# A change to a kernel

A Trainium2 kernel in raw Bass. Each change is traced through the code before it is run; then its result is given, and at the end why.

## The inputs

From the reference program:

~~~python
D_MODEL = 1024
BATCH = 1
SEQ = 512
DEPTH = 2
GRID_W = 64
CTX_LEN = 256
N_MOD = 9
D_FF = 2816
MACARON = 0.5
A_HEADS = 8
QK_NOPE = 64
QK_ROPE = 32
V_DIM = 64
Q_RANK = 384
KV_RANK = 256
A_WIDTH = A_HEADS * V_DIM
ATTN_SCALE = 1.0 / math.sqrt(QK_NOPE + QK_ROPE)
ROPE_BASE = 10000.0
Q_BLOCK = 128
CHUNK = 128
B_GROUPS = 4
B_GROUP_CH = 128
B_WIDTH = B_GROUPS * B_GROUP_CH
OFF_KV = Q_RANK
OFF_KR = Q_RANK + KV_RANK
OFF_B = OFF_KR + QK_ROPE
IN_E = OFF_B + 2 * B_WIDTH
CONV_W = 31
LN_EPS = 1e-5
RMS_EPS = 1e-6
ALPHA = (2 * DEPTH) ** 0.25
BETA = (8 * DEPTH) ** -0.25
N_EVEN = (DEPTH + 1) // 2
N_ODD = DEPTH // 2
_first_inputs = first_inputs
_narrow_inputs = first_inputs
DEPTH_2 = 1
GLA_HEADS = 4
GLA_DK = 128
GLA_DV = 128
GLA_RANK = 16
GLA_TAU = 16.0
GLA_CHUNK = 16
DIL_PATTERNS = ((128, 1), (512, 4), (2048, 16))
DIL_GROUPS = 3
DIL_HEADS = 4
DIL_DH = 128
DIL_BLOCK = 128
N_GROUPS = 4
EXPERTS_PER_GROUP = 8
N_EXPERTS = N_GROUPS * EXPERTS_PER_GROUP
TOP_K = 2
def setup_inputs(seed=0):
    out = dict(first_inputs(seed))
    for name, value in second_inputs(seed + 1).items():
        if name != "x":
            out[name + "_2"] = value
    return out
def setup_inputs(seed=0):
    import zlib
    import numpy as np
    out = dict(_drawn_inputs(seed))
    spreads = {}
    factors = {'gla_out_norm_g_2': 3.579,
     'dil_q_norm_g_2': 8.0,
     'dil_k_norm_g_2': 8.0,
     'b_branch_gate_2': 8.0,
     'b_router_group_2': 6.793,
     'b_router_expert_2': 6.36,
     'norm2_g_2': 2.827}
    for name, (base, spread) in spreads.items():
        noise = np.random.default_rng([zlib.crc32(name.encode()), seed]).standard_normal(out[name].shape)
        drawn = base * np.exp(spread * noise) if base else spread * noise
        out[name] = jnp.asarray(drawn.astype(out[name].dtype))
    for name, factor in factors.items():
        out[name] = (out[name] * factor).astype(out[name].dtype)
    return out
~~~

## The kernel

This version passes the check below. Parts that the changes do not touch are left out, as marked.

~~~python
import math
from contextlib import ExitStack
import concourse.bass as bass
from concourse import mybir
P = 128
ACT = mybir.ActivationFunctionType
ALU = mybir.AluOpType
AXX = mybir.AxisListType.X
F32 = mybir.dt.float32
F32R = mybir.dt.float32r
U32 = mybir.dt.uint32
I32 = mybir.dt.int32
D = 1024
KD = D // P
# ... lines 15 to 19 left out
KF = FF // P
FG = 8
FGS, FREST = KF // FG, KF % FG
# ... lines 23 to 38 left out
EXPERTS = 32
EG = 8
NG = 4
# ... lines 42 to 47 stand in the diff
           ("dil_k_norm_g_2", 3), ("b_branch_gate_2", 16), ("norm2_g_2", 8)]
COLUMN = {}
# ... lines 50 to 56 left out
    def sem(self, name):
        s = self.nc.alloc_semaphore(name)
        self.stage_sems.append(s)
        return s
# ... lines 61 to 64 left out
class Extra:
    def __init__(self, layer, first, count, conds, early=False):
        self.layer, self.first, self.count, self.conds, self.early = layer, first, count, conds, early
FIRST_MOD = 12
MOD_IN_F00 = Extra(0, FIRST_MOD, 8, 2)
MOD_IN_F01 = Extra(1, 0, 4, 1, early=True)
MOD_IN_F10 = Extra(1, 12, 8, 1, early=True)
CH = FG + 4
def extras_of(n, extra):
    if extra is None:
        return [0] * (n + 4)
    steps = n if extra.early and n < FG else n + 3
    each, more = divmod(extra.count, steps)
    return [each + (c < more) for c in range(steps)] + [0] * (n + 4 - steps)
# ... lines 79 to 86 left out
class WeightRing:
    def __init__(self, ring, landed):
        self.ring, self.landed = ring, landed
        self.sections, self.total, self.issued, self.taken, self.entered = [], 0, 0, 0, 0
        self.used = {}
# ... lines 92 to 94 left out
    def _load(self, sp, n, i, r):
        base, per, _, _, source = self.sections[n]
# ... lines 97 to 100 left out
        elif base + per * i + r >= SLOTS:
            before = base + per * i + r - SLOTS
# ... lines 103 to 110 left out
        for n, (base, per, bodies, tail, _) in enumerate(self.sections):
# ... lines 112 to 133 left out
        base, per, bodies, tail, _ = self.sections[self.entered - 1]
# ... lines 135 to 155 left out
def span(at, n):
    return slice(at, at + n) if isinstance(at, int) else bass.ds(at, n)
def sweep(w, cols=256):
# ... lines 159 to 179 left out
    def ffn_plan(l, s, extra=None):
# ... lines 181 to 196 left out
        w.plan(FGS, 0, group(0, FG), per=len(group_loads(FG, extra)))
        w.plan(0, len(group_loads(FREST, extra)), group(FGS, FREST), per=2 * len(group_loads(FG, extra)))
# ... lines 199 to 214 left out
        at = (1 - r % 2) * D + (r // 2) * 256 + i * 512
# ... lines 216 to 241 left out
    for idx in range(first, last):
        x = mod[:, 0:conds, 8 * idx:8 * idx + 8]
        if idx in (1, 4, 7):
            link(dve.tensor_scalar(x, x, 1.0, None, ALU.add))
        if idx in (2, 8):
            link(dve.tensor_scalar(x, x, 0.5, None, ALU.mult))
def load_and_modulate(k, chosen, gate_rows):
    nc, a, W = k.nc, k.a, k.weights
    NT = T0 // P
    with ExitStack() as st:
        sb = lambda n, shape, dt=F32: st.enter_context(nc.sbuf_tensor(n, shape, dt))
# ... lines 253 to 256 left out
        sem = lambda n: k.sem(f"ld_{n}")
        s_x = [sem(f"tokens{i}") for i in range(NT // 2)]
# ... lines 259 to 267 stand in the diff
        cols = half(6)[:, 0:144].rearrange("p (m w) -> p m w", w=2)
        turned = lambda j: half((4, 5, 7)[j % 3])
        FIRST = ("c", "c_ctx")
        COLUMNS = {KD + 1: (0, 6), KD + 2: (6, 11), KD + 3: (11, 16)}
        def x_part(j):
            t, h = divmod(j, 2)
            return k.X[:, 4 * h:4 * h + 4, t * P:(t + 1) * P], turned(j).rearrange("p (a b) -> p a b", a=4)
        @block.sync
        def _(sp):
            for name in FIRST:
                sp.dma_start(vec[COLUMN[name]:COLUMN[name] + KD, 0, :], k.flat[name]).then_inc(s_first, 16)
            sp.dma_start(k.ident[:], a["k_ident"]).then_inc(s_con, 16)
# ... lines 280 to 283 left out
        def _(pool):
            pool.memset(k.ones[:], 1.0).then_inc(s_clear, 1)
# ... lines 286 to 289 left out
            for name, count in VECTORS:
                if name in FIRST:
                    continue
                done = 0
                while done < count:
                    row = COLUMN[name] + done
                    m = min(P - row % P, count - done)
                    pool.dma_start(vec[row % P:row % P + m, row // P, :], k.flat[name][done:done + m, :]).then_inc(s_vec, 16)
# ... lines 298 to 303 stand in the diff
                return pe.transpose(half(6)[:, at:at + P], vec[:, c, :], k.ident[:])
            def turn_tokens(j):
# ... lines 306 to 308 left out
                if j >= 3:
                    pe.wait_ge((s_xa, s_xd)[(j - 3) % 2], (j - 3) // 2 + 1)
                for c in range(4):
                    ins = pe.transpose(turned(j)[:, c * P:(c + 1) * P], rows[:, t, (4 * h + c) * P:(4 * h + c + 1) * P], k.ident[:])
                ins.then_inc(s_xt, 1)
            def product(n):
                for piece in range(2):
# ... lines 316 to 321 left out
                    ins.then_inc(s_done, 1)
            pe.wait_ge(s_con, 16)
            pe.wait_ge(s_first, 32)
            pe.transpose(half(6)[:, 512 - 2 * KD:512], vec[0:2 * KD, 0, :], k.ident[0:2 * KD, 0:2 * KD]).then_inc(s_vt, 1)
# ... lines 326 to 328 left out
            for n in range(FIRST_MOD):
# ... lines 330 to 341 left out
                if n == KD - 1:
                    pe.wait_ge(s_xa, NT)
                    pe.wait_ge(s_xd, NT)
                if n == KD + 1:
                    pe.wait_ge(s_row, 4)
                    pe.wait_ge(s_vc, 2)
                if n in COLUMNS:
                    for m in range(*COLUMNS[n]):
# ... lines 350 to 355 stand in the diff
                raw = W.take(act)
                for at in (0, 1024):
                    if n >= 2:
                        act.wait_ge(s_done, 2 * n - 3 + at // 1024)
                    act.activation(w_hi[:, n % 2, at:at + 1024], raw[:, at:at + 1024], ACT.Copy).then_inc(s_hi, 1)
# ... lines 361 to 363 left out
            act.wait_ge(s_pad, 1)
            act.activation(cond4[:, :, 0:2], k.cond[:].rearrange("p w k -> p k w"), ACT.Copy).then_inc(s_chi, 1)
            for j in range(0, 2 * NT, 2):
                act.wait_ge(s_xt, j + 1)
                act.activation(*x_part(j), ACT.Copy).then_inc(s_xa, 1)
            for n in range(FIRST_MOD):
                chunk_hi(n)
                if n == KD:
                    act.wait_ge(s_done, 2 * KD)
                    for r in (0, 2):
                        act.activation(mrows[:, 512 * r:512 * r + 512], half(r), ACT.Copy).then_inc(s_row, 1)
            act.wait_ge(s_done, 2 * FIRST_MOD)
            act.activation(gate_rows[:, 0:512], half(4), ACT.Copy).then_inc(s_gate, 1)
            act.wait_ge(s_gate, 1)
        @block.vector
        def _(dve):
# ... lines 380 to 398 left out
            for c in range(FIRST_MOD):
# ... lines 400 to 403 left out
                if c == KD:
                    dve.wait_ge(s_done, 2 * KD)
                    for r in (1, 3):
                        dve.tensor_copy(mrows[:, 512 * r:512 * r + 512], half(r)).then_inc(s_row, 1)
                    dve.wait_ge(s_vt, 3)
                    dve.tensor_copy(k.col[:, 512:COL_TILES * P], half(6)[:, 0:COL_TILES * P - 512]).then_inc(s_vc, 1)
            dve.wait_ge(s_cols, len(COLUMNS))
            dve.wait_ge(s_vc, 2)
            finish_modulation(dve, link, k.mod[0], cols, k.b_mod(0), 0, 2, 2)
            dve.wait_ge(s_done, 2 * FIRST_MOD)
            link(dve.tensor_copy(gate_rows[:, 512:1024], half(5)))
def idle_products(k, pe, bank, n):
    for _ in range(n):
        pe.matmul(bank[:, 0:P], k.ident[:], k.ones[:], start=True, stop=True)
def unread(k):
    return k.PS[2][:, 7 * P:]
def split_product(pe, bank, w_hi, w_lo, x_hi, x_lo, halves, start, stop):
    passes = ((w_hi, x_hi), (w_hi, x_lo), (w_lo, x_hi))
    for n, (w, x) in enumerate(passes):
        for at, width in halves:
# ... lines 424 to 429 stand in the diff
    halves = [(0, 512)] + ([(512, T - 512)] if T > 512 else [])
    mod = k.mod[l]
    per = len(group_loads(FG, extra))
    assert per % SLOTS == 0 and FREST >= 4
    with ExitStack() as st:
        sb = lambda n, shape, dt: st.enter_context(nc.sbuf_tensor(f"{name}_{n}", shape, dt))
# ... lines 436 to 439 left out
        sem = lambda n: k.sem(f"{name}_{n}")
        s_hi, s_lo, s_mod, s_xhi, s_xlo, s_tile, s_silu, s_mul, s_fhi, s_flo, s_scaled, s_add = (
# ... lines 442 to 444 left out
        s_acc, s_col, s_ch, s_sum = sem("modulation_sums"), sem("modulation_columns"), sem("chain"), sem("x_sum")
# ... lines 446 to 453 stand in the diff
        CREDIT = 2
# ... lines 455 to 471 left out
        def _(pe):
            def group(i, n):
                for c in range(n + 4):
# ... lines 475 to 479 left out
                    def free(b):
# ... lines 481 to 488 left out
                        elif f >= 2:
                            pe.wait_ge(s_mul, i * FG + (f - 1))
# ... lines 491 to 493 left out
                    if c == 1 and gate:
                        pe.wait_ge(s_gate, 1)
# ... lines 496 to 507 left out
                    else:
                        for b in range(2):
                            free(b)
# ... lines 511 to 531 stand in the diff
                    ins = pe.matmul(cols[:, 8 * (idx + 2) + m, :], rows[0:34, m * P:(m + 1) * P], chosen[0:34, :], start=True, stop=True)
                ins.then_inc(s_gcol, 1)
            idle_products(k, pe, G[0], 6)
# ... lines 535 to 540 stand in the diff
                rows = KD if c < n or c >= CH else n
                raw = W.take_in_loop(act, i, 2 + group_loads(n, extra).index(("ffn", c)) if c > 1 or i else c, per)
                act.activation(w_hi[:, c % 2, 0:rows * 256], raw[:, 0:rows * 256], ACT.Copy).then_inc(s_hi, 1)
            def group(i, n, last=False):
                for c in range(n + 4):
                    if c < n:
                        for b in range(2):
# ... lines 548 to 553 left out
                            else:
                                act.wait_ge(s_mul, i * FG + (f + 1))
# ... lines 556 to 575 left out
        def _(dve):
# ... lines 577 to 582 left out
            def group(i, n, last=False):
                for c in range(n + 4):
                    for b in range(2):
# ... lines 586 to 595 left out
                        elif c % 2:
                            dve.wait_ge(s_silu, i * FG + (f + 1))
                            dve.wait_ge(s_tile, i * (2 * CH) + (2 * c + b + 1))
                            dve.tensor_tensor(tmp[:, b, :], tmp[:, b, :], U[b][:, 0:T], ALU.mult).then_inc(s_mul, 1)
                            dve.wait_ge(s_fhi, i * FG + (f + 1))
                            dve.tensor_tensor(f_lo[:, f, :], tmp[:, b, :], f_hi[:, f, :].bitcast(F32), ALU.subtract).then_inc(s_flo, 1)
                    before = sum(extras_of(n, extra)[:c])
                    for q in range(before, before + extras_of(n, extra)[c]):
                        modulation(i, n, q)
                    if not last or c + 2 < n + 4:
                        chunk_lo(i, c + 2, n)
# ... lines 607 to 623 stand in the diff
                    dve.tensor_tensor(k.X[:, kk, 0:T], k.X[:, kk, 0:T], k.rstd[:, 0:T], ALU.mult).then_inc(s_nrm, 1)
            def modulated(kk):
# ... lines 626 to 646 left out
            if gate:
                dve.wait_ge(s_gcol, 1)
                finish_modulation(dve, lambda ins: chained(dve, s_ch, n, ins), mod, cols, k.b_mod(l), idx + 2, idx + 3, conds)
                dve.sem_inc(s_gate, 1)
            chunk_lo(0, 1, FG)
            dve.wait_ge(s_scaled, 1)
            with dve.Fori(0, FGS) as i:
# ... lines 654 to 660 stand in the diff
STEPS = dict(added=KD, summed=KD - 1, mean=1, centred=KD, squared=KD, acc=KD - 1, var=1, rs=1, root=2, scaled=KD, hi=KD, lo=KD, tiles=KD)
class Ledger:
    def __init__(self, k):
        self.sem = {n: [k.sem(f"norm_{n}{u}") for u in range(2)] for n in STEPS}
        self.chain, self.cols, self.rescaled, self.kept = (k.sem(f"norm_{n}") for n in ("chain", "columns", "rescaled", "kept"))
        self.done = {n: 0 for n in STEPS}
        self.norms, self.n_kept, self.n = 0, 0, [0]
class Boundary:
    def __init__(self, k, st, name, ledger, columns, bufs, operand, keeps=True, **changed):
        sb = lambda n: st.enter_context(k.nc.sbuf_tensor(f"{name}_{n}", [P, KD], F32))
        self.k, self.ledger, self.gain, self.shift, self.source = k, ledger, *columns, k.X
        self.h_hi, self.h_lo = operand
        self.R, self.ssq, self.sq, self.z = bufs
        self.A, self.B, self.AG, self.AB = (sb(n) for n in ("scale", "shift", "alpha_gain", "alpha_shift"))
        self.base = dict(ledger.done)
        for n, count in STEPS.items():
            ledger.done[n] += changed.get(n, count)
        ledger.norms += 1
        self.idle = dict(mean=0, var=0, lo=(0, 0))
        self.nth = ledger.norms
        self.kept_before = ledger.n_kept
        ledger.n_kept += KD if keeps else 0
# ... lines 683 to 693 left out
    def sums(self, u):
# ... lines 695 to 741 left out
        self.inc(dve.tensor_tensor(self.ssq, self.sq[:, 0, :] if kk == 1 else self.ssq, self.sq[:, kk, :], ALU.add), "acc", u)
# ... lines 743 to 759 left out
        at = self.half(u)
# ... lines 761 to 786 left out
class Modulated(Boundary):
    def __init__(self, k, st, name, ledger, l, idx, ln, bufs, operand, bias=None):
        super().__init__(k, st, name, ledger, [k.col[:, COLUMN[n] + ln:COLUMN[n] + ln + KD] for n in ("ln_g", "ln_b")], bufs, operand)
        self.mod, self.idx, self.bias = k.mod[l], idx, bias
    def columns(self, dve):
        link = lambda ins: chained(dve, self.ledger.chain, self.ledger.n, ins)
        j = 24 * self.idx
        shift, scale = self.mod[:, 0, j:j + 8], self.mod[:, 0, j + 8:j + 16]
        dve.tensor_tensor(self.A[:], self.gain, scale, ALU.mult)
        link(dve.tensor_tensor(self.B[:], self.shift, scale, ALU.mult))
        dve.tensor_tensor(self.B[:], self.B[:], shift, ALU.add)
        dve.tensor_scalar(self.AG[:], self.gain, ALPHA, None, ALU.mult)
        link(dve.tensor_scalar(self.AB[:], self.shift, ALPHA, None, ALU.mult))
        if self.bias is not None:
            link(dve.tensor_tensor(self.k.cond2[:], self.bias, self.mod[:, 0, j + 16:j + 24], ALU.mult))
            link(dve.tensor_tensor(self.AB[:], self.AB[:], self.k.cond2[:], ALU.add))
        dve.sem_inc(self.ledger.cols, 1)
class Activated(Boundary):
    def __init__(self, k, st, name, ledger, columns, bufs, operand):
        super().__init__(k, st, name, ledger, columns, bufs, operand, keeps=False, added=0, tiles=0)
        self.source = self.finished = None
# ... lines 808 to 826 left out
    def columns(self, dve):
        dve.sem_inc(self.ledger.cols, 1)
# ... lines 829 to 840 left out
        at = self.half(u)
        self.inc(dve.tensor_tensor(self.h_lo[:, kk, at], self.z[:, kk % 4, :], self.h_hi[:, kk, at].bitcast(F32), ALU.subtract), "lo", u)
class Twice(Boundary):
    def __init__(self, k, st, name, ledger, columns, second_gain, bufs, operand):
        super().__init__(k, st, name, ledger, columns, bufs, operand, squared=2 * KD, var=2, rs=2, root=4, scaled=2 * KD)
        self.second_gain = second_gain
    def columns(self, dve):
        dve.sem_inc(self.ledger.cols, 1)
# ... lines 849 to 882 left out
        at = self.half(u)
# ... lines 884 to 893 left out
class Opening:
    def region(self, w, c):
        return w[:, SLOT * (c % 2):SLOT * (c % 2) + SLOT]
    def pe_head(self, pe, nb, during):
        k = self.k
        for u in range(2):
            for c in range(2):
# ... lines 901 to 906 left out
                for kk in range(KD):
                    nb.wait(pe, "lo", kk + 1, u)
                    for b in range(2):
                        bank = k.PS[2 * c + b][:, 512 * u:512 * u + HALF]
                        ins = split_product(pe, bank, hi[:, kk, b * P:(b + 1) * P], lo[:, kk, b * P:(b + 1) * P],
                                            self.h_hi[:, kk, at], self.h_lo[:, kk, at], [(0, HALF)], kk == 0, kk == KD - 1)
                        if u and kk == KD - 1:
# ... lines 914 to 920 stand in the diff
        self.A = extra.count if extra else 0
        assert self.per % SLOTS == 0
        sem = lambda n: k.sem(f"{name}_{n}")
        (self.s_hi, self.s_lo, self.s_mod, self.s_xhi, self.s_xlo, self.s_tile, self.s_silu, self.s_mul, self.s_fhi, self.s_flo, self.s_scaled,
         self.s_add) = (sem("weights_hi"), sem("weights_lo"), sem("modulated"), sem("h_hi"), sem("h_lo"), sem("tiles"), sem("silu"),
                        sem("product"), sem("hidden_hi"), sem("hidden_lo"), sem("scaled"), sem("added"))
        self.s_nrm, self.s_xn, self.s_acc, self.s_col, self.s_ch, self.s_sum = (
# ... lines 928 to 933 stand in the diff
        return 2 + group_loads(n, self.extra).index(("ffn", c)) if c > 1 or not isinstance(i, int) or i else c
# ... lines 935 to 943 left out
    def sync(self, sp):
        def used(first, n):
            def of_load(i, r):
                what, at = group_loads(n, self.extra)[r]
                if what == "mod":
                    return self.s_acc, (i + first) * (self.A * KD) + (at + 1) * KD
# ... lines 950 to 973 stand in the diff
        pe.wait_ge(self.s_lo, i * CH + (c + 1))
# ... lines 975 to 978 left out
        def free(b):
# ... lines 980 to 987 left out
            elif f >= 2:
                pe.wait_ge(self.s_mul, i * FG + (f - 1))
# ... lines 990 to 1004 left out
        else:
            for b in range(2):
                free(b)
# ... lines 1008 to 1014 stand in the diff
    def pe_tail(self, pe, nb, during):
        pe.wait_ge(self.s_silu, FGS * FG + FREST)
        for u in range(2):
            for j, t in enumerate(ORDER[u]):
                pe.wait_ge(self.s_lo, FGS * CH + (FREST + t + 1))
                hi, lo = (wide(self.tail_region(w, t), 256, FREST) for w in (self.w_hi, self.w_lo))
                for b in range(2):
# ... lines 1022 to 1025 left out
                    for kk in range(FREST):
                        if u == 0 and x == 0:
                            pe.wait_ge(self.s_flo, FGS * FG + (kk + 1))
# ... lines 1029 to 1033 left out
    def act_hi(self, act, i, c, n):
        rows = KD if c < n or c >= CH else n
        raw = self.raw(act, i, c, n)
        act.activation(self.region(self.w_hi, c)[:, 0:rows * 256], raw[:, 0:rows * 256], ACT.Copy).then_inc(self.s_hi, 1)
# ... lines 1038 to 1083 left out
    def dve_gate(self, dve, i, c, halves=False):
        k = self.k
        for b in range(2):
# ... lines 1087 to 1091 left out
            dve.tensor_tensor(cut, cut, U, ALU.mult).then_inc(self.s_mul, 1)
# ... lines 1093 to 1103 left out
    def dve_modulation(self, dve, i, n, c):
        before = sum(extras_of(n, self.extra)[:c])
        for q in range(before, before + extras_of(n, self.extra)[c]):
# ... lines 1107 to 1115 stand in the diff
                else:
# ... lines 1117 to 1122 stand in the diff
                self.dve_lo(dve, i, 2, n)
                self.dve_modulation(dve, i, n, 0)
# ... lines 1125 to 1135 left out
                if c == n - 1:
                    return
# ... lines 1138 to 1144 stand in the diff
def by_bank(bank):
    return bank[:].rearrange("p (u t) -> p u t", u=2)[:, :, 0:HALF]
def split_halves(x):
    return x.rearrange("p (u t) -> p u t", u=2)
class Projection:
    def __init__(self, k, st, name, source, bufs, base):
        self.k, self.source, self.base = k, source, base
        self.x_hi, self.x_lo, self.w_hi, self.w_lo = bufs
        sem = lambda n: k.sem(f"{name}_{n}")
        self.s_xhi, self.s_xlo, self.s_hi, self.s_lo = sem("x_hi"), sem("x_lo"), sem("weights_hi"), sem("weights_lo")
        self.loads = 4
# ... lines 1156 to 1217 left out
class Convolution(Opening):
    def __init__(self, k, st, name, bufs, base, Y, out, tmp, diag):
        self.k, self.base, self.Y, self.out, self.tmp, self.diag = k, base, Y, out, tmp, diag
        self.h_hi, self.h_lo, self.w_hi, self.w_lo = bufs
        sem = lambda n: k.sem(f"{name}_{n}")
        self.s_hi, self.s_lo, self.s_tile, self.s_gate, self.s_value, self.s_edges = (
            sem("weights_hi"), sem("weights_lo"), sem("tiles"), sem("gates"), sem("values"), sem("edges"))
        self.s_diag, self.s_tap, self.s_acc, self.s_out = sem("diagonals"), sem("taps"), sem("sums"), sem("convolved")
        self.loads = 8
        self.bias, self.wdw, self.bdw = (norm_columns(k, n) for n in ("o_b_pw1", "o_w_dw", "o_b_dw"))
        self.n_acc = 0
        self.first_diag = [sum(ON_PE[:m]) for m in range(KD + 1)]
        self.n_diag = 0
# ... lines 1231 to 1358 left out
class Halves:
    ORDER = ((0, 1, 2, 3), (1, 2, 0, 3))
    def __init__(self, k, st, name, bufs, spare, base):
        self.k, self.base, self.spare = k, base, spare
        self.h_hi, self.h_lo, self.w_hi, self.w_lo = bufs
        sem = lambda n: k.sem(f"{name}_{n}")
        self.s_hi, self.s_lo = ([sem(f"{n}{c}") for c in range(4)] for n in ("weights_hi", "weights_lo"))
        self.loads = 4
        self.order = [[2 * c + b for c in self.ORDER[u] for b in range(2)] for u in range(2)]
# ... lines 1368 to 1372 left out
        at = SLOT * (2, 0, 1)[c]
# ... lines 1374 to 1407 left out
class Gates(Opening):
    def __init__(self, k, st, name, bufs, base, out):
        self.k, self.base, self.out = k, base, out
        self.h_hi, self.h_lo, self.w_hi, self.w_lo = bufs
        sem = lambda n: k.sem(f"{name}_{n}")
        self.s_hi, self.s_lo, self.s_tile, self.s_out = sem("weights_hi"), sem("weights_lo"), sem("tiles"), sem("gates")
        self.loads = 2
# ... lines 1415 to 1442 left out
class Crossing:
    def __init__(self, nb, gate, order, bank, following, first=0, done=None, free=(4, 6), sums=(3, 4, 1), adds=None):
        self.nb, self.gate, self.order, self.bank, self.following, self.first = nb, gate, order, bank, following, first
        self.done, self.free = first if done is None else done, free
        self.mean_at, self.var_tile, self.var_at = sums
        self.adds = adds or dict(mean=[0], centre={4: [1]}, var=[2, 3], sweep={0: [4], 1: [5], 2: [6], 4: [7]})
# ... lines 1449 to 1509 left out
    def dve(self, dve, prepare=lambda: None):
        self.dve_first_half(dve, prepare)
        scale_and_split(dve, self.nb, 0, lambda kk: self.second(dve, self.adds["sweep"].get(kk, ())))
        self.following.dve_lo(dve, 0, 1, FG)
        self.second(dve, self.adds.get("late", ()))
        centre_and_square(dve, self.nb, 1)
        self.nb.dve_rs(dve, 1)
        scale_and_split(dve, self.nb, 1)
# ... lines 1518 to 1577 left out
class Activation(Crossing):
    def __init__(self, nb, following, after):
        self.nb, self.following, self.after, self.order = nb, following, after, [list(range(KD))] * 2
# ... lines 1581 to 1609 left out
    def dve(self, dve):
        nb, after = self.nb, self.after
        nb.dve_last_sum(dve, 0, self.order[0])
        nb.dve_last_sum(dve, 1, self.order[1])
        for kk in range(KD):
            nb.dve_centre(dve, 0, kk)
        nb.dve_rs(dve, 0)
        self.following.chunk_lo(dve, 0)
        scale_and_split(dve, nb, 0)
        self.following.chunk_lo(dve, 2)
        def early(at):
            return lambda kk: [after.dve_add(dve, 0, x) for x in at.get(kk, ())]
        centre_and_square(dve, nb, 1, early({3: (0, 1), 7: (2,)}))
        nb.dve_rs(dve, 1)
        self.following.chunk_lo(dve, 3)
        after.dve_add(dve, 0, 3)
        scale_and_split(dve, nb, 1, early({1: (4,), 5: (5,)}))
ON_PE = (10, 10, 11, 11, 11, 11, 12, 12)
def trunk(k, room, operand, gates):
    nc, W = k.nc, k.weights
    with ExitStack() as st:
        sb = lambda n, shape, dt=F32: st.enter_context(nc.sbuf_tensor(f"trunk_{n}", shape, dt))
        source = room[:, 0:KD * S].rearrange("p (k t) -> p k t", k=KD)
# ... lines 1633 to 1638 stand in the diff
        def base(stage):
            at.append(at[-1] + stage.loads)
            return stage
# ... lines 1642 to 1654 left out
        with ExitStack() as hidden:
            f_hi, f_lo = (hidden.enter_context(nc.sbuf_tensor(f"trunk_{n}", [P, FG, S], F32R)) for n in ("hidden_hi", "hidden_lo"))
        with ExitStack() as convolved:
            conv_out = convolved.enter_context(nc.sbuf_tensor("trunk_convolved", [P, KD, S], F32))
            spare = [convolved.enter_context(nc.sbuf_tensor(f"trunk_spare{i}", [P, SLOT], F32R)) for i in range(2)]
# ... lines 1660 to 1667 stand in the diff
        three = base(Ffn(k, st, "f11", 1, 1, 2, None, bufs, at[-1]))
        last = base(Gates(k, st, "g_gates", in_bufs, at[-1], gates))
# ... lines 1670 to 1672 left out
        gate = lambda l, idx: lambda m: k.mod[l][:, 0, 24 * idx + 16 + m:24 * idx + 17 + m]
# ... lines 1674 to 1700 left out
        def _(pe):
# ... lines 1702 to 1705 left out
            def through(stage, over):
                for c in range(2, FG + 4):
                    stage.pe_chunk(pe, 0, FG, c)
                with pe.Fori(1, FGS) as i:
                    stage.pe_group(pe, i, FG)
                for c in range(FREST):
# ... lines 1712 to 1718 stand in the diff
            through(one, to_two)
            through(two, to_conv)
# ... lines 1721 to 1795 left out
def running_sum(dve, k, T, m, wait_tile, done):
# ... lines 1797 to 1799 left out
    before = k.X[:, 0, 0:T] if m == 1 else k.x_sum[:, 0:T]
    dve.tensor_tensor(k.x_sum[:, 0:T], before, k.X[:, m, 0:T], ALU.add).then_inc(done, 1)
class Job:
    def __init__(self, pe, act=None, dve=None, chunk=None):
        self.pe, self.act, self.dve, self.chunk = pe, act, dve, chunk
class InputNorm:
    def __init__(self, k, st, segments, z, squares, idx):
        sb = lambda n, shape: st.enter_context(k.nc.sbuf_tensor(f"n00_{n}", shape, F32))
        self.k, self.segments, self.z, self.idx = k, segments, z, idx
        self.sq, self.ssq, self.R = *squares, sb("rstd", [P, T0])
        self.A, self.B = sb("scale", [P, 2, KD]), sb("shift", [P, 2, KD])
        self.AG, self.AB = sb("alpha_gain", [P, KD]), sb("alpha_shift", [P, KD])
        sem = lambda n: k.sem(f"n00_{n}")
        (self.s_mean, self.s_cen, self.s_sq, self.s_var, self.s_rs, self.s_root, self.s_cols, self.s_z, self.s_rescaled, self.s_chain,
         self.s_acc) = (
            sem("mean"), sem("centred"), sem("squared"), sem("var"), sem("rs"), sem("root"), sem("columns"), sem("scaled"), sem("rescaled"),
            sem("chain"), sem("square_sums"))
        self.mu, self.var = k.PS[0][:, 0:T0], k.PS[1][:, 0:T0]
    BY_DVE = 4
    def steps(self):
# ... lines 1820 to 1823 left out
        for at, n in halves:
# ... lines 1825 to 1849 left out
        for i, (which, at, n, kk) in enumerate(self.steps()):
# ... lines 1851 to 1880 left out
        which, at, n, kk = self.steps()[i]
# ... lines 1882 to 1886 left out
        for i, (which, at, n, kk) in enumerate(self.steps()):
# ... lines 1888 to 1902 left out
class Parts:
    def __init__(self, k, st, name, *sources, width=S, norm=None, ready=None, loaded=None):
        sb = lambda n, shape: st.enter_context(k.nc.sbuf_tensor(f"{name}_{n}", shape, F32R))
        self.width, self.norm = width, norm
        self.w_hi, self.w_lo = sb("w_hi", [P, 2, SLOT]), sb("w_lo", [P, 2, SLOT])
        self.tiles, self.rhs, self.rows, self.cols = [], [], [], []
# ... lines 1909 to 1962 left out
    def token_jobs(self, dve, act=lambda t: None):
        x_hi, x_lo, _ = self.rhs[0]
        chunks = [self.chunk(4, 512) for _ in range(2)]
# ... lines 1966 to 1997 left out
        x_hi, x_lo, at = self.rhs[source]
# ... lines 1999 to 2013 left out
def product_stage(k, name, jobs, used=(), pool=None, dve_first=None, dve_last=None, loads=(), pe_needs_loads=True, parts=None, later_loads=(), tail=None, ahead=0, behind=0):
# ... lines 2015 to 2018 left out
    count = lambda js, j: sum(x <= j for x in js)
    chunks = len(parts.rows) if parts else 0
    last_of = [max(j for j, job in enumerate(jobs) if job.chunk == n) for n in range(chunks)]
    with ExitStack() as st:
        sem = lambda n: k.sem(f"{name}_{n}")
        s = Core()
        s.out, s.act, s.dve, s.chain, s.load, s.pool = (
            sem("products"), sem("act"), sem("dve"), sem("chain"), sem("load"), sem("pool"))
# ... lines 2027 to 2193 left out
        sb = lambda n, shape: st.enter_context(nc.sbuf_tensor(n, shape, F32))
# ... lines 2195 to 2287 left out
        sb = lambda n, shape: outer.enter_context(nc.sbuf_tensor(n, shape, F32))
# ... lines 2289 to 2295 left out
def even_heads(k, QT, KT, V, AB, CQ, CKV, KR, UT, VT, WS, BS, rope, swap, loaded):
    nc, a = k.nc, k.a
    QUAD = HEADS // 2
    with ExitStack() as st:
        sb = lambda n, shape: st.enter_context(nc.sbuf_tensor(n, shape, F32))
# ... lines 2301 to 2312 left out
        def columns(weights, x, segments, kt, at):
            def pe_part(pe, bank, s):
                w = weights(pe)
                for kk in range(kt):
                    for lo, n in segments:
                        ins = pe.matmul(bank[:, lo:lo + n], w[:, kk, at:at + P], x[:, kk, lo:lo + n], start=kk == 0, stop=kk == kt - 1)
                return ins
            return pe_part
# ... lines 2321 to 2371 left out
        turned = len(jobs)
# ... lines 2373 to 2390 left out
def latent_attention(k, QT, KT, V, AB, P_hi, P_lo):
# ... lines 2392 to 2394 left out
    with ExitStack() as st:
        sb = lambda n, shape: st.enter_context(nc.sbuf_tensor(n, shape, F32))
        probs, low_buf = sb("att_probs", [P, 8, T0]), sb("att_low_part", [P, 2, S])
        mx, neg, rs, ri = sb("mx", [P, 8]), sb("neg", [P, 8]), sb("rs", [P, 8]), sb("ri", [P, 8])
        sem = lambda n: k.sem(f"att_{n}")
        s_sc, s_mx, s_nm, s_exp, s_ri, s_pa, s_pd, s_t, s_hi, s_lo, s_pv, s_low, s_o = (
            sem("scores"), sem("max"), sem("negmax"), sem("exp"), sem("rinv"), sem("probs_act"), sem("probs_dve"), sem("turned"),
            sem("turned_hi"), sem("turned_lo"), sem("pv"), sem("low_part"), sem("out"))
        Pr = lambda n: probs[:, 4 * ((n // 4) % 2) + n % 4, :]
        block = st.enter_context(nc.Block())
        T = lambda n: k.PS[2][:, 512 * (n % 2):512 * (n % 2) + 512]
# ... lines 2406 to 2533 left out
def second_block(k, room, out, stop):
    nc = k.nc
    k.h_dram = [nc.dram_tensor(f"normed_input{i}", (P, KD, S), F32R).ap() for i in range(2)]
    with ExitStack() as st:
        R, OG = (room[:, at:at + GH * S].rearrange("p (h t) -> p h t", h=GH) for at in (0, GH * S))
        with ExitStack() as early:
            alibi_room = early.enter_context(nc.sbuf_tensor("alibi_room", [P, 2 * KD * S], F32))
        with ExitStack() as inner:
            operand = [inner.enter_context(nc.sbuf_tensor(f"operand_{n}", [P, KD, S], F32R)) for n in ("hi", "lo")]
# ... lines 2543 to 2569 left out
    def __init__(self, sb):
        N = GH * NCH
        self.one = sb("decay_of_chunk", [P, N])
        self.before = {g: sb(f"decay_before_in_{g}", [P, N]) for g in self.LEVELS}
        self.behind = {g: sb(f"decay_behind_in_{g}", [P, N]) for g in self.LEVELS}
        self.whole = {g: sb(f"decay_of_{g}", [P, N // g]) for g in self.LEVELS}
# ... lines 2576 to 2582 left out
        one = cut(self.one, 2)
# ... lines 2584 to 2603 left out
        sb = lambda n, shape: st.enter_context(nc.sbuf_tensor(n, shape, F32))
# ... lines 2605 to 2691 left out
    def __init__(self, k, OG):
        self.k, self.first, self.OG = k, None, OG
        self.s_sum, self.s_ln, self.s_exp, self.s_gated, self.s_done = (k.sem(f"gs_{n}") for n in ("sums", "logs", "roots", "gated", "scaled"))
# ... lines 2695 to 2715 left out
    def dve(self, dve):
        for t in (ST - 2, ST - 1):
            self.dve_scaled(dve, t)
        dve.wait_ge(self.s_done, ST)
# ... lines 2720 to 2726 left out
        sb = lambda n, shape: st.enter_context(nc.sbuf_tensor(f"gs_{n}", shape, F32))
        KET, AT, SS = sb("k_to_end_turned", [P, ST - 1, S]), sb("att", [P, 3, 2, P]), sb("states", [P, GH, 2, P])
        sq = sb("squares", [P, 2, GH, P])
        tail.first = sb("first_roots", [P, 2, GH, P])
        sem = lambda n: k.sem(f"gs_{n}")
# ... lines 2732 to 2911 left out
def dilated_scores(k, dil, shared, OA):
# ... lines 2913 to 2918 left out
    with ExitStack() as st:
# ... lines 2920 to 2934 left out
        T = lambda j: k.PS[2][:, 512 * (j % 2):512 * (j % 2) + 512]
# ... lines 2936 to 3113 left out
def project_and_route(k, MX, XR, XG, gates, last_gates, pairs, ids, tokens):
# ... lines 3115 to 3117 left out
    with ExitStack() as st:
# ... lines 3119 to 3144 left out
        s_ld, s_lt, s_t, s_ca, s_lg, s_ch, s_act, s_rk, s_rows, s_iota, s_gn, s_slot, s_ids = (
# ... lines 3146 to 3384 left out
def experts(k, XR, XG, pairs, ids, tokens, gates, last_gates, out):
    nc = k.nc
    raw, landed = k.raw, k.raw_landed
    with ExitStack() as st:
# ... lines 3389 to 3397 left out
        s_hi, s_lo, s_mm, s_xt, s_xh, s_xl, s_silu, s_he, s_ht, s_hh, s_hl, s_ya = (
# ... lines 3399 to 3415 left out
        XP, G, U, Y, HP = k.PS[0], k.PS[1][:, 0:512], k.PS[1][:, 512:1024], k.PS[2], k.PS[3][:, 0:512]
# ... lines 3417 to 3725 left out
def build(nc, a, out, stop=None):
# ... lines 3727 to 3737 left out
        if name not in k.flat:
            k.flat[name] = flat(a[name], "o (k p) -> (o k) p")
# ... lines 3740 to 3745 stand in the diff
        k.b_mod = lambda l: k.col[:, COLUMN["b_mod"] + 72 * l:COLUMN["b_mod"] + 72 * l + 72]
        k.cond = sb("cond", [P, 2, KD])
# ... lines 3748 to 3751 left out
        k.PS = [st.enter_context(nc.psum_tensor(f"banks{i}", [P, 1024], F32)) for i in range(4)]
        landed = [st.enter_context(nc.semaphore(f"weights_landed{i}")) for i in range(SLOTS)]
# ... lines 3754 to 3757 left out
        with ExitStack() as first:
            chosen = first.enter_context(nc.sbuf_tensor("ada_chosen", [P, 2], F32))
            gate_rows = first.enter_context(nc.sbuf_tensor("ada_gate_rows", [P, D], F32))
# ... lines 3761 to 3820 left out
~~~

## The check

Each version is built for the chip and then run in the instruction-level simulator with its race detector on. The run must end, and the outputs must be finite and agree with the reference within bounds. A version can fail by a data race, a semaphore race, a deadlock, NaN or inf, wrong values, a read of memory that it has not written, or a refusal by the build. The simulator fills memory that was never written with NaN and refuses most reads of bytes that still belong to an earlier tile.

## Change 1, to the kernel above

~~~diff
--- before.py
+++ after.py
@@ -42,6 +42,7 @@
 DE = 512
 SLOTS = 4
 SLOT = 2048
+BLOCK = 32
 VECTORS = [("c", 8), ("c_ctx", 8), ("b_mod", 144), ("ln_g", 48), ("ln_b", 48), ("e_q_norm", 3), ("e_kv_norm", 2),
            ("o_b_pw1", 16), ("o_w_dw", 8 * TAPS), ("o_b_dw", 8), ("o_ln_g", 8), ("o_ln_b", 8), ("o_b_out", 8),
            ("norm1_g_2", 8), ("b_gla_a_2", 4), ("gla_out_norm_g_2", 1), ("dil_q_norm_g_2", 3),
@@ -259,9 +260,9 @@
         s_con, s_first, s_vec, s_zero, s_clear, s_vt, s_vc, s_silu, s_chi, s_clo = (
             sem("consts"), sem("first_vectors"), sem("vectors"), sem("vector_zeros"), sem("cleared"), sem("vectors_turned"),
             sem("vectors_copied"), sem("silu"), sem("cond_hi"), sem("cond_lo"))
-        s_hi, s_lo, s_done, s_xt, s_xa, s_xd, s_row, s_gate, s_cols, s_ch, s_pad = (
+        s_hi, s_lo, s_done, s_xt, s_xa, s_xd, s_row, s_gate, s_cols, s_ch, s_pad, s_fold = (
             sem("w_hi"), sem("w_lo"), sem("products"), sem("x_turned"), sem("x_copied_act"), sem("x_copied_dve"), sem("mod_rows"),
-            sem("gate_rows"), sem("mod_columns"), sem("chain"), sem("cond_padded"))
+            sem("gate_rows"), sem("mod_columns"), sem("chain"), sem("cond_padded"), sem("fold"))
         block = st.enter_context(nc.Block())
         base = W.taken
         half = lambda r: k.PS[r // 2][:, 512 * (r % 2):512 * (r % 2) + 512]
@@ -298,6 +299,9 @@
                     done += m
                     n += 1
             k.n_vec = n
+            pool.wait_ge(s_con, 16)
+            for i in range(0, P, BLOCK):
+                pool.tensor_copy(k.fold[i:i + BLOCK, :], k.ident[i:i + BLOCK, i:i + BLOCK]).then_inc(s_fold, 1)
         @block.tensor
         def _(pe):
             def turn_vectors(c, at):
@@ -350,6 +354,7 @@
                         ins = pe.matmul(cols[:, m, :], mrows[0:34, m * P:(m + 1) * P], chosen[0:34, :], start=True, stop=True)
                     ins.then_inc(s_cols, 1)
             pe.wait_ge(s_clear, 2)
+            pe.wait_ge(s_fold, P // BLOCK)
         @block.scalar
         def _(act):
             def chunk_hi(n):
@@ -424,6 +429,24 @@
             ins = pe.matmul(bank[:, at:at + width], w, x[:, at:at + width],
                             start=start and n == 0, stop=stop and n == len(passes) - 1)
     return ins
+class ColumnSums:
+    def __init__(self, k, sem, partial, conds, spare):
+        self.k, self.partial, self.conds, self.spare = k, partial, conds, spare
+        self.s_turn, self.s_red = sem("modulation_turned"), sem("modulation_partial_sums")
+    def dve(self, dve, acc, q, done):
+        conds = self.conds
+        for x in range(conds):
+            dve.transpose(self.spare[:, x, :], acc[:, x, :]).then_inc(self.s_turn, 1)
+        for x in range(conds):
+            dve.wait_ge(self.s_turn, done * conds + (x + 1))
+            ins = dve.tensor_reduce(self.partial[:, x, span(2 * q, 2), :], self.spare[:, x, :].rearrange("p (h b c) -> p h b c", h=2, c=BLOCK),
+                                    AXX, ALU.add)
+            ins.then_inc(self.s_red, 1)
+    def pe(self, pe, out, chunks, done):
+        pe.wait_ge(self.s_red, chunks * self.conds)
+        for b in range(P // BLOCK):
+            ins = pe.matmul(out[b * BLOCK:(b + 1) * BLOCK], self.k.fold[:], self.partial[:, :, 0:2 * chunks, b], start=True, stop=True)
+        ins.then_inc(done, 1)
 def ffn_stage(k, name, l, s, idx, segments, extra=None, norm=None, gate=None):
     nc, W = k.nc, k.weights
     T = sum(n for _, _, n in segments)
@@ -446,8 +469,8 @@
         s_gcol, s_gate = sem("gate_columns"), sem("gate_ready")
         A, conds = (extra.count, extra.conds) if extra else (0, 0)
         if extra:
-            slots = 4 // conds
-            acc = sb("modulation_acc", [P, slots, conds, 256], F32)
+            acc, turned = sb("modulation_acc", [P, conds, 256], F32), sb("modulation_turned", [P, conds, 256], F32)
+            sums = ColumnSums(k, sem, sb("partial_sums", [P, conds, 2 * (FGS + 1) * A, P // BLOCK], F32), conds, turned)
         cols = k.PS[3][:, T0:T0 + 144].rearrange("p (m w) -> p m w", w=2)
         block = st.enter_context(nc.Block())
         G, U, Y = k.PS[0:2], k.PS[2:4], k.PS[0:2]
@@ -511,21 +534,6 @@
                             for kk in range(rows):
                                 ins = step(b, kk)
                             ins.then_inc(s_tile, 1)
-                    if c >= n:
-                        columns(i, n, range(c - 2 if c == n else c - 1, c))
-                    elif c and c % 2 == 0:
-                        pe.wait_ge(s_mul, i * FG + c)
-                        columns(i, n, range(c - 2, c))
-            def columns(i, n, steps):
-                before = sum(extras_of(n, extra)[:steps[0]])
-                for q in range(before, before + sum(extras_of(n, extra)[c] for c in steps)):
-                    pe.wait_ge(s_acc, i * (A * KD * conds) + (q + 1) * KD * conds)
-                    for half in range(2):
-                        j = i * (2 * A) + (2 * (extra.first + q) + half)
-                        for w in range(conds):
-                            out = cols[:, j:j + 1, w] if isinstance(j, int) else cols[:, bass.ds(j, 1), w]
-                            ins = pe.matmul(out, acc[:, q % slots, w, half * P:(half + 1) * P], k.ones[:, 0:1], start=True, stop=True)
-                    ins.then_inc(s_col, 1)
             if gate:
                 chosen, rows = gate
                 for m in range(KD):
@@ -535,6 +543,9 @@
             with pe.Fori(0, FGS) as i:
                 group(i, FG)
             group(FGS, FREST)
+            if extra:
+                first = 2 * extra.first
+                sums.pe(pe, cols[:, first:first + 2 * (FGS + 1) * A, :].rearrange("p m w -> p w m"), (FGS + 1) * A, s_col)
         @block.scalar
         def _(act):
             def chunk_hi(i, c, n):
@@ -607,17 +618,17 @@
             def modulation(i, n, q):
                 w = wide(W.take_in_loop(dve, i, 2 + group_loads(n, extra).index(("mod", q)), per))
                 done = i * (A * KD * conds) + q * KD * conds
-                if q >= slots:
-                    dve.wait_ge(s_col, i * A + (q - slots + 1))
                 for kk in range(KD):
                     for x in range(conds):
-                        out = acc[:, q % slots, x, :]
+                        out = acc[:, x, :]
                         if kk == 0:
                             ins = dve.tensor_scalar(out, w[:, kk, :], k.cond[:, x, kk:kk + 1], None, ALU.mult)
                         else:
                             dve.wait_ge(s_acc, done + ((kk - 1) * conds + x + 1))
                             ins = dve.scalar_tensor_tensor(out, w[:, kk, :], k.cond[:, x, kk:kk + 1], out, ALU.mult, ALU.add)
                         ins.then_inc(s_acc, 1)
+                dve.wait_ge(s_acc, done + KD * conds)
+                sums.dve(dve, acc, i * A + q, i * A + q)
             dve.sem_inc(s_add, CREDIT)
             def scaled(kk):
                 if norm:
@@ -654,7 +665,7 @@
                 group(i, FG)
             group(FGS, FREST, last=True)
             if extra:
-                dve.wait_ge(s_col, (FGS + 1) * A)
+                dve.wait_ge(s_col, 1)
                 finish_modulation(dve, lambda ins: chained(dve, s_ch, n, ins), k.mod[extra.layer], cols, k.b_mod(extra.layer),
                                   extra.first // 4, 9, conds)
         W.skip(2 + FGS * per + len(group_loads(FREST, extra)))
@@ -914,7 +925,7 @@
                             ins.then_inc(self.s_tile, 1)
                     during(u, c, kk)
 class Ffn(Opening):
-    def __init__(self, k, st, name, l, s, idx, extra, bufs, base):
+    def __init__(self, k, st, name, l, s, idx, extra, bufs, base, partial=None):
         self.k, self.idx, self.extra, self.base, self.mod = k, idx, extra, base, k.mod[l]
         self.h_hi, self.h_lo, self.f_hi, self.f_lo, self.w_hi, self.w_lo, self.tmp, self.acc = bufs
         self.per = len(group_loads(FG, extra))
@@ -928,6 +939,8 @@
             sem("x_scaled"), sem("x_normed"), sem("modulation_sums"), sem("modulation_columns"), sem("chain"), sem("x_sum"))
         self.n = [0]
         self.cols = k.PS[3][:, T0:T0 + 144].rearrange("p (m w) -> p m w", w=2)
+        if extra:
+            self.sums = ColumnSums(k, sem, partial, 1, self.acc[:, 1:2, :])
         self.loads = 2 + FGS * self.per + len(group_loads(FREST, extra))
     CREDIT = 2
     def ordinal(self, c, i, n):
@@ -950,24 +963,9 @@
                 return self.s_lo, (i + first) * CH + (at + 1)
             return of_load
         self.k.weights.ahead(sp, lambda i, r: (self.s_lo, r + 1), used(0, FG), used(FGS, FREST))
-    def pe_columns(self, pe, i, n, steps):
-        before = sum(extras_of(n, self.extra)[:steps[0]])
-        slots = 4
-        for q in range(before, before + sum(extras_of(n, self.extra)[c] for c in steps)):
-            pe.wait_ge(self.s_acc, i * (self.A * KD) + (q + 1) * KD)
-            for half in range(2):
-                j = i * (2 * self.A) + (2 * (self.extra.first + q) + half)
-                out = self.cols[:, j:j + 1, 0] if isinstance(j, int) else self.cols[:, bass.ds(j, 1), 0]
-                ins = pe.matmul(out, self.acc[:, q % slots, half * P:(half + 1) * P], self.k.ones[:, 0:1], start=True, stop=True)
-            ins.then_inc(self.s_col, 1)
-    def pe_after(self, pe, i, n, c):
-        if not self.extra:
-            return
-        if c >= n:
-            self.pe_columns(pe, i, n, range(c - 2 if c == n else c - 1, c))
-        elif c and c % 2 == 0:
-            pe.wait_ge(self.s_mul, i * FG + c)
-            self.pe_columns(pe, i, n, range(c - 2, c))
+    def pe_columns(self, pe):
+        first, chunks = 2 * self.extra.first, (FGS + 1) * self.A
+        self.sums.pe(pe, self.cols[:, first:first + 2 * chunks, 0:1].rearrange("p m w -> p w m"), chunks, self.s_col)
     def pe_chunk(self, pe, i, n, c, x_ready=None):
         k = self.k
         G, U, Y = k.PS[0:2], k.PS[2:4], k.PS[0:2]
@@ -1008,7 +1006,6 @@
                 for kk in range(rows):
                     ins = step(b, kk)
                 ins.then_inc(self.s_tile, 1)
-        self.pe_after(pe, i, n, c)
     def pe_group(self, pe, i, n, x_ready=None):
         for c in range(n + 4):
             self.pe_chunk(pe, i, n, c, x_ready)
@@ -1107,9 +1104,7 @@
             r = 2 + group_loads(n, self.extra).index(("mod", q))
             w = wide(self.k.weights.landed_at(dve, self.base + r, i, self.per))
             done = i * (self.A * KD) + q * KD
-            if q >= 4:
-                dve.wait_ge(self.s_col, i * self.A + (q - 3))
-            out = self.acc[:, q % 4, :]
+            out = self.acc[:, 0, :]
             for kk in range(KD):
                 if kk == 0:
                     ins = dve.tensor_scalar(out, w[:, kk, :], self.k.cond[:, 0, kk:kk + 1], None, ALU.mult)
@@ -1117,6 +1112,8 @@
                     dve.wait_ge(self.s_acc, done + kk)
                     ins = dve.scalar_tensor_tensor(out, w[:, kk, :], self.k.cond[:, 0, kk:kk + 1], out, ALU.mult, ALU.add)
                 ins.then_inc(self.s_acc, 1)
+            dve.wait_ge(self.s_acc, done + KD)
+            self.sums.dve(dve, self.acc[:, 0:1, :], i * self.A + q, i * self.A + q)
     def dve_group(self, dve, i, n, last=False, first=False, tail=False, between=lambda c: None):
         for c in range(n + 4):
             if first and c == 0:
@@ -1138,7 +1135,7 @@
             elif not last or c + 2 < n + 4:
                 self.dve_lo(dve, i, c + 2, n)
     def dve_finish(self, dve):
-        dve.wait_ge(self.s_col, (FGS + 1) * self.A)
+        dve.wait_ge(self.s_col, 1)
         first = self.extra.first
         finish_modulation(dve, lambda ins: chained(dve, self.s_ch, self.n, ins), self.k.mod[self.extra.layer], self.cols,
                           self.k.b_mod(self.extra.layer), first // 4, (first + 3 * self.A) // 4, 1)
@@ -1633,6 +1630,8 @@
         h_hi, h_lo = operand
         w_hi, w_lo = sb("weights_hi", [P, 3 * SLOT], F32R), sb("weights_lo", [P, 3 * SLOT], F32R)
         tmp, acc = sb("swiglu", [P, 2, S]), sb("modulation_acc", [P, 4, 256])
+        partials = [acc[:, 2 + i:3 + i, 0:2 * (FGS + 1) * e.count * (P // BLOCK)].rearrange("p x (m b) -> p x m b", b=P // BLOCK)
+                    for i, e in enumerate((MOD_IN_F01, MOD_IN_F10))]
         norm_bufs = sb("rstd", [P, S]), k.x_sum[:, S:S + HALF], k.X[:, :, S:S + HALF], sb("scaled", [P, 4, HALF])
         ledger = Ledger(k)
         at = [W.taken]
@@ -1660,8 +1659,8 @@
         bufs = (h_hi, h_lo, f_hi, f_lo, w_hi, w_lo, tmp, acc)
         in_bufs = (h_hi, h_lo, w_hi, w_lo)
         out = base(Projection(k, st, "e_out", source, in_bufs, at[-1]))
-        one = base(Ffn(k, st, "f01", 0, 1, 2, MOD_IN_F01, bufs, at[-1]))
-        two = base(Ffn(k, st, "f10", 1, 0, 0, MOD_IN_F10, bufs, at[-1]))
+        one = base(Ffn(k, st, "f01", 0, 1, 2, MOD_IN_F01, bufs, at[-1], partials[0]))
+        two = base(Ffn(k, st, "f10", 1, 0, 0, MOD_IN_F10, bufs, at[-1], partials[1]))
         conv = base(Convolution(k, st, "c_in", in_bufs, at[-1], room[:].rearrange("p (k t) -> p k t", k=KD), conv_out, tmp,
                                 acc[:].rearrange("p a (b c) -> p (a b) c", c=P)))
         back = base(Halves(k, st, "c_out", in_bufs, spare, at[-1]))
@@ -1712,7 +1711,7 @@
                     stage.pe_chunk(pe, FGS, FREST, c)
                 def in_tail(u, x, kk):
                     if stage.extra and (u, x, kk) == (0, 1, FREST - 1):
-                        stage.pe_columns(pe, FGS, FREST, range(FREST - 2, FREST))
+                        stage.pe_columns(pe)
                     over.pe_in_tail(pe, u, x, kk)
                 stage.pe_tail(pe, over.nb, in_tail)
                 over.pe_head(pe)
@@ -3740,6 +3739,7 @@
     with ExitStack() as st:
         sb = lambda n, shape, dt=F32: st.enter_context(nc.sbuf_tensor(n, shape, dt))
         k.ident, k.ones = sb("ident", [P, P]), sb("ones", [P, P])
+        k.fold = sb("fold", [P, BLOCK])
         k.rms_eps = sb("rms_eps", [P, 1])
         k.col = sb("col", [P, COL_TILES * P])
         k.mod = [sb(f"mod{l}", [P, 2, 72]) for l in range(2)]
~~~

### Trace

1. The hunks, in order.
- `BLOCK = 32`, a constant.
- Load stage: new semaphore `s_fold`. Pool waits `s_con` and copies four 32x32 diagonal blocks of `k.ident` into `k.fold`; PE waits `s_fold` for 4.
- New class `ColumnSums`: DVE `transpose` into `spare`, `tensor_reduce` into `partial`, then four PE matmuls with `k.fold`. Semaphores `s_turn`, `s_red`.
- `ffn_stage`: `acc` loses its slots; `turned` and `partial_sums` are new. PE `columns` goes, with its waits on `s_mul` and `s_acc`; one `sums.pe` follows the last group.
- DVE `modulation`: loses the `s_col` wait, gains an `s_acc` wait and `sums.dve`; the final `s_col` wait becomes 1.
- `Ffn`: the same rewrite, with `partial` passed in and `spare` as `acc[:, 1:2, :]`.
- `trunk`: `partials` are carved from `acc[:, 2]` and `acc[:, 3]`; `in_tail` calls `pe_columns(pe)`.
- `build`: `k.fold`, [128, 32].

2. The arithmetic. Is a block transpose the right thing here? The Trainium skill's VectorE page says the transpose works on 32x32 blocks independently. So `spare[32a+r, 32g+c] = acc[32a+c, 32g+r]`. The view `"p (h b c) -> p h b c"` with h=2, c=32 gives b=4, and reducing c gives `partial[32a+r, h, b]`, the sum over c of `acc[32a+c, 128h+32b+r]`. `k.fold[32a+r, j]` is 1 where r=j. The matmul for b therefore puts at partition 32b+j the sum over all 128 rows of `acc[:, 128h+32b+j]`. The removed code put the sum of column `half * P + m` at partition m, which is the same number. Only summation order differs.

3. Column indices. KF=22, so FGS=2 and FREST=6, three groups. For f00 A=8, giving 24 chunks: chunk 0 writes `partial` columns 0:2, chunk 12 writes 24:26, chunk 23 writes 46:48. Output starts at `first = 24` and covers 24:72. The old index `i * (2 * A) + 2 * (extra.first + q) + half` is 24 for the first and 16*2+2*(12+7)+1=71 for the last, equal to the new extremes. F01: 12 chunks, columns 0:24. F10: 24 chunks, 24:72. Every column that the matmul reads is written by a reduce.

4. `partials` sizes. F01: 2*3*4*4=96 of the 256 columns; F10: 2*3*8*4=192. Rows 0, 1, 2 and 3 of `acc` hold the accumulator, the transposed copy and the two partials. They are disjoint, so stage two's DVE writes cannot meet a PE read left from stage one.

5. `k.fold`. Who writes it before PE reads? Pool waits `s_con` for 16, the same wait PE uses before using `k.ident`, then makes four copies at partitions 0, 32, 64, 96, each incrementing `s_fold`. PE waits for 4 before leaving the load stage. All four blocks cover 128 rows, and both operands are SBUF, legal on Pool. Ordered.

6. DVE order, conds=2, chunk 0. After the KD steps `s_acc` reaches 16 and `dve.wait_ge(s_acc, done + KD * conds)` holds until then. Two transposes take `s_turn` to 2; reduce x=0 waits 1, x=1 waits 2. Chunk 1: waits 3 and 4; chunk 23: 47 and 48. `s_red` ends at 48 = 24*2, which PE awaits. `s_turn` and `s_red` have single waiters, one incrementing engine each.

7. Can the next chunk overwrite `acc` while a transpose reads it? Each reduce sits behind the completion of the transpose for its x, and the next `tensor_scalar` is issued after both. Closed by `dve.wait_ge(self.s_turn, ...)`.

8. Can the next transpose overwrite `spare` under the previous reduce, since DVE never waits `s_red`? Between them lie eight accumulation steps, each behind an `s_acc` wait on the previous, and a last wait for the full count. The Trainium skill describes ScalarE, VectorE and GpSimd queues as strict FIFO; a later instruction's completion is awaited before this transpose. That is a write after read on one engine, far apart.

9. Matmul operands. lhsT `k.fold` is [128, 32], rhs [128, conds, 2*chunks] with an element step of 4, out 32 partitions at 0, 32, 64, 96 with N of 96 for f00. All are F32, N is below 512. The skill's TensorE page allows an output starting at those partitions as column tile. The four matmuls use distinct quadrants, so one's `start=True` clears no other's bits. The increment on the fourth suffices, as matmuls complete in program order.

10. PSUM bank of `cols`. Given T0 = SEQ + CTX_LEN = 768, it lies at columns 768:912 of `PS[3]`, the bank that also holds the second half of U[1]. Does removing `pe.wait_ge(s_mul, i * FG + c)` expose U? That wait preceded the removed `columns` writes; reuse of the tiles is guarded by `free(b)` with `pe.wait_ge(s_mul, i * FG + (f - 1))`. In f00 the new matmuls follow the last output products, which consume `f_lo`, produced after the product that reads U. No DVE read of that bank remains.

11. The trunk's position. F01's early extras in the last group are [1,1,1,1,0,0], so its old tail call emitted nothing; now it writes at (0, 1, FREST-1). F10's are [2,2,1,1,1,1], so its old tail call did write there, through the same `pe_tail`. By then `s_flo` for all FREST tiles has been awaited, so U is consumed. The tile banks in lines 1029 to 1033 and the crossing's reads are left out, a residual doubt for F01 only.

12. Deadlock. PE's wait on `s_red` needs only DVE group work; DVE's `s_col >= 1` wait comes after its last modulation. PE in the groups no longer waits on modulation's `s_acc`, and DVE no longer waits for PE there. No cycle appears. The `diag` view of `acc` belongs to the convolution; `s_col` now fires after every partial is read, as `dve_finish` requires. The writer of `diag` is left out.

13. Space: f00 grows from 4096 to 2048+2048+1536 bytes per partition, plus 128 for `k.fold`. The total cannot be formed, the growth is small.

14. Weighing. No certain fault was met. Remaining doubts are F01's tail position and builder acceptance of the transpose, the reduce and 32-partition outputs. The riskiest new access is PE reading `partial` and writing the bank of U; `pe.wait_ge(self.s_red, chunks * self.conds)` and the earlier `s_flo` waits close it. The forecast is a pass.

Verdict before the run: it passes the check (chance of passing: 74 in 100).

### Result

The version passed the check. It also gave the right result on a Trainium2 chip.

## Why change 1 passed

A near version read memory that it had not written, or went out of bounds:

~~~text
RuntimeError: Attempt to read data for sbuf tensor trunk_hidden_hi (id: 104) accessed memory that's potentially conflicting with
  - f01_partial_sums (line 435, 
~~~

From that version to this one:

~~~diff
--- before.py
+++ after.py
@@ -431,7 +431,6 @@
     return ins
 class ColumnSums:
-    def __init__(self, k, st, sem, name, chunks, conds, spare):
-        self.k, self.conds, self.spare = k, conds, spare
-        self.partial = st.enter_context(k.nc.sbuf_tensor(f"{name}_partial_sums", [P, conds, 2 * chunks, P // BLOCK], F32))
+    def __init__(self, k, sem, partial, conds, spare):
+        self.k, self.partial, self.conds, self.spare = k, partial, conds, spare
         self.s_turn, self.s_red = sem("modulation_turned"), sem("modulation_partial_sums")
     def dve(self, dve, acc, q, done):
@@ -472,5 +471,5 @@
         if extra:
             acc, turned = sb("modulation_acc", [P, conds, 256], F32), sb("modulation_turned", [P, conds, 256], F32)
-            sums = ColumnSums(k, st, sem, name, (FGS + 1) * A, conds, turned)
+            sums = ColumnSums(k, sem, sb("partial_sums", [P, conds, 2 * (FGS + 1) * A, P // BLOCK], F32), conds, turned)
         cols = k.PS[3][:, T0:T0 + 144].rearrange("p (m w) -> p m w", w=2)
         block = st.enter_context(nc.Block())
@@ -927,5 +926,5 @@
                     during(u, c, kk)
 class Ffn(Opening):
-    def __init__(self, k, st, name, l, s, idx, extra, bufs, base):
+    def __init__(self, k, st, name, l, s, idx, extra, bufs, base, partial=None):
         self.k, self.idx, self.extra, self.base, self.mod = k, idx, extra, base, k.mod[l]
         self.h_hi, self.h_lo, self.f_hi, self.f_lo, self.w_hi, self.w_lo, self.tmp, self.acc = bufs
@@ -942,5 +941,5 @@
         self.cols = k.PS[3][:, T0:T0 + 144].rearrange("p (m w) -> p m w", w=2)
         if extra:
-            self.sums = ColumnSums(k, st, sem, name, (FGS + 1) * self.A, 1, self.acc[:, 1:2, :])
+            self.sums = ColumnSums(k, sem, partial, 1, self.acc[:, 1:2, :])
         self.loads = 2 + FGS * self.per + len(group_loads(FREST, extra))
     CREDIT = 2
@@ -1632,4 +1631,6 @@
         w_hi, w_lo = sb("weights_hi", [P, 3 * SLOT], F32R), sb("weights_lo", [P, 3 * SLOT], F32R)
         tmp, acc = sb("swiglu", [P, 2, S]), sb("modulation_acc", [P, 4, 256])
+        partials = [acc[:, 2 + i:3 + i, 0:2 * (FGS + 1) * e.count * (P // BLOCK)].rearrange("p x (m b) -> p x m b", b=P // BLOCK)
+                    for i, e in enumerate((MOD_IN_F01, MOD_IN_F10))]
         norm_bufs = sb("rstd", [P, S]), k.x_sum[:, S:S + HALF], k.X[:, :, S:S + HALF], sb("scaled", [P, 4, HALF])
         ledger = Ledger(k)
@@ -1659,6 +1660,6 @@
         in_bufs = (h_hi, h_lo, w_hi, w_lo)
         out = base(Projection(k, st, "e_out", source, in_bufs, at[-1]))
-        one = base(Ffn(k, st, "f01", 0, 1, 2, MOD_IN_F01, bufs, at[-1]))
-        two = base(Ffn(k, st, "f10", 1, 0, 0, MOD_IN_F10, bufs, at[-1]))
+        one = base(Ffn(k, st, "f01", 0, 1, 2, MOD_IN_F01, bufs, at[-1], partials[0]))
+        two = base(Ffn(k, st, "f10", 1, 0, 0, MOD_IN_F10, bufs, at[-1], partials[1]))
         conv = base(Convolution(k, st, "c_in", in_bufs, at[-1], room[:].rearrange("p (k t) -> p k t", k=KD), conv_out, tmp,
                                 acc[:].rearrange("p a (b c) -> p (a b) c", c=P)))
~~~

The easiest place to break was where the partial sums of the two trunk stages live. The passing version carves them out of a buffer the trunk already holds: `partials = [acc[:, 2 + i:3 + i, ...` takes row 2 for f01 and row 3 for f10, with 2*3*4*4=96 and 2*3*8*4=192 of 256 columns. Row 0 is the accumulator and row 1 the transposed copy, so the four uses are disjoint and no new allocation is made inside `trunk`.

The near version instead had `ColumnSums` call `st.enter_context(k.nc.sbuf_tensor(f"{name}_partial_sums", ...))`. In `trunk` that call ran while `Ffn` was constructed, after `with ExitStack() as hidden:` had allocated `f_hi, f_lo` and closed. The handles outlive the block, so their bytes were free to be given again. The message names that pair: a read of `trunk_hidden_hi` conflicts with `f01_partial_sums`. The rule comes from the code and the message: a tensor allocated after a closed scope may take that scope's bytes, though its handles are still used.

In `ffn_stage` the buffer is still a fresh tensor, allocated with the stage's others. The sum itself holds: 32x32 block transposes, reduced over `c`, then folded by `k.fold`.

The trace in hindsight. The forecast was right. Step 4 decided the case in part: it recounted 96 and 192 columns and showed rows 0 to 3 of `acc` disjoint, but it did not name the risk of a new allocation after the `hidden` scope closes, which the carve avoids. One clause of step 8 is false: the first accumulation step, under `if kk == 0:`, has no `s_acc` wait, so only seven of the eight wait on the previous one; the conclusion stands, because the full-count wait comes before the next transpose. The words of step 12 that DVE no longer waits for PE hold for the modulation's `s_col` wait only: in the groups DVE still waits on `s_tile`. Recounted: 24 chunks for f00 and f10, 12 for F01, `s_red` 48 in f00, `cols` at 768 to 912, and f00 growth from 4096 to 5632 bytes. Steps 11 and 12 left F01's tail position and the writer of `diag` open because their lines are left out; step 13 formed no space total; step 14 left the builder's acceptance open. The result settles these for the check, and the right result on the chip agrees.

To carry over. When a change adds a buffer to a stage constructed after an `ExitStack` scope has closed while its tensors are still used, check whether the buffer is a new allocation or a slice of a live one, and that the slices are disjoint.
